# A change to a kernel

A Trainium2 kernel in raw Bass. Each change is traced through the code before it is run; then its result is given, and at the end why.

## The inputs

From the reference program:

~~~python
D_MODEL = 2048
BATCH = 1
SEQ = 512
DEPTH = 1
GRID_W = 64
HEAD_DIM = 128
MIX_WIDTH = D_MODEL
NA_WIDTH = MIX_WIDTH // 2
DA_WIDTH = MIX_WIDTH - NA_WIDTH
NA_HEADS = NA_WIDTH // HEAD_DIM
DA_HEADS = DA_WIDTH // HEAD_DIM
DA_QK_DIM = HEAD_DIM // 2
NA_WIN_ROWS_MAX = 8
NA_WIN_COLS = 16
T5_BUCKETS = 32
T5_MAX_DIST = 128
D_FF = -(-8 * D_MODEL // (3 * 256)) * 256
Q_BLOCK = 128
EPS = 1e-6
PROJ_WIDTH = 3 * NA_WIDTH + 2 * DA_HEADS * 2 * DA_QK_DIM + DA_WIDTH
kernel_name = "hybrid_na_diffattn_adaln_block"
_drawn_inputs = setup_inputs
def setup_inputs(seed: int = 0) -> dict:
    key = jax.random.key(seed)
    ks = jax.random.split(key, 20)
    f32 = jnp.float32
    D = D_MODEL
    nrm = lambda k, shape, s: jax.random.normal(k, shape, f32) * s
    return {
        "x": nrm(ks[0], (BATCH, SEQ, D), 1.0),
        "c": nrm(ks[1], (BATCH, D), 1.0),
        "w_ada": nrm(ks[2], (DEPTH, D, 6 * D), 0.5 * D ** -0.5),
        "b_ada": nrm(ks[3], (DEPTH, 6 * D), 0.01),
        "norm1_g": 1.0 + nrm(ks[4], (DEPTH, D), 0.02),
        "w_in": nrm(ks[5], (DEPTH, D, PROJ_WIDTH), D ** -0.5),
        "na_rpb": nrm(ks[6], (DEPTH, NA_HEADS, 2 * NA_WIN_ROWS_MAX - 1, 2 * NA_WIN_COLS - 1), 0.5),
        "na_out_g": 1.0 + nrm(ks[7], (DEPTH, NA_WIDTH), 0.02),
        "da_lambda": nrm(ks[8], (DEPTH, 4, DA_QK_DIM), 0.1),
        "da_subln_g": 1.0 + nrm(ks[9], (DEPTH, HEAD_DIM), 0.02),
        "t5_table": nrm(ks[10], (T5_BUCKETS, DA_HEADS), 0.5),
        "w_out": nrm(ks[11], (DEPTH, MIX_WIDTH, D), MIX_WIDTH ** -0.5),
        "norm2_g": 1.0 + nrm(ks[12], (DEPTH, D), 0.02),
        "w_gate": nrm(ks[13], (DEPTH, D, D_FF), D ** -0.5),
        "w_up": nrm(ks[14], (DEPTH, D, D_FF), D ** -0.5),
        "w_down": nrm(ks[15], (DEPTH, D_FF, D), D_FF ** -0.5),
        "final_g": 1.0 + nrm(ks[16], (D,), 0.02),
    }
def setup_inputs(seed=0):
    import zlib
    import numpy as np
    out = dict(_drawn_inputs(seed))
    spreads = {}
    factors = {'b_ada': 3.978,
     'norm1_g': 8.0,
     'na_out_g': 8.0,
     'da_lambda': 5.745,
     'da_subln_g': 8.0,
     't5_table': 2.825,
     'norm2_g': 8.0,
     'final_g': 2.906}
    for name, (base, spread) in spreads.items():
        noise = np.random.default_rng([zlib.crc32(name.encode()), seed]).standard_normal(out[name].shape)
        drawn = base * np.exp(spread * noise) if base else spread * noise
        out[name] = __import__('jax').numpy.asarray(drawn.astype(out[name].dtype))
    for name, factor in factors.items():
        out[name] = (out[name] * factor).astype(out[name].dtype)
    return out
~~~

## The kernel

This version passes the check below. Parts that the changes do not touch are left out, as marked.

~~~python
import math
from contextlib import ExitStack
import numpy as np
import concourse.bass as bass
from concourse import mybir
from concourse.alu_op_type import AluOpType as ALU
F32 = mybir.dt.float32
F32R = mybir.dt.float32r
ACT = mybir.ActivationFunctionType
AX = mybir.AxisListType
P = 128
D = 2048
S = 512
KT = D // P
# ... lines 15 to 33 left out
PW = HALF * P
PH = 7
HS = S // 2
# ... lines 37 to 43 left out
LAM_INIT = 0.8 - 0.6 * math.exp(-0.3 * 0)
BIG = 1e30
LAG = 1
BW = 2 * (NAH - 1) * GW
RAW_A, RAW_B = 6, 4
FIRST = 2
KA, KB = 8, 7
# ... lines 51 to 57 stand in the diff
assert HEAD0 + 4 * NK == 6 * NK
AO = 8
ADA = {"na4": (6, -6), "da4": (4, 48 - 4 * (NAH + 1))}
ADA_O = 72
MIX_POOL = 8
MLP0 = WO0 + 2 * KT
STR0 = MLP0 + 4 * NPL
# ... lines 65 to 85 left out
def layer(nc, x, c, w_ada, b_ada, norm1_g, w_first, w_in, rpb, na_g, lam_p, sub_g, t5, w_out, norm2_g, w_gu, w_down,
          final_g, out):
    ctx = ExitStack()
    with ctx:
        def sb(name, cols, dt=F32, parts=P):
            return ctx.enter_context(nc.sbuf_tensor(name, [parts, cols], dt))
        def sem(name):
            return ctx.enter_context(nc.semaphore(name))
# ... lines 94 to 99 left out
        X = sb("X", KT * S)
# ... lines 101 to 103 left out
        raw = sb("raw", RAW_A * PW)
# ... lines 105 to 112 left out
        ones = sb("ones", P)
# ... lines 114 to 158 left out
        V_lo = V_low[:, :]
        bias = att[:, 14 * S:14 * S + BW]
        na_rows = bias[:, 0:4 * SW].rearrange("p (r e) -> p r e", r=GR)
        na_mid, na_left, na_right = [bias[:, at * SW:(at + n) * SW] for at, n in ((4, 4), (8, 3), (11, 3))]
        PN_hi, PN_lo = split_att[:, 0:2 * S], split_att[:, 2 * S:4 * S]
        first = [att[:, 1024 * s:1024 * s + 1024] for s in range(8)]
        mod_rows = [att[:, 2048 * s:2048 * s + 2048] for s in range(4)]
# ... lines 166 to 172 stand in the diff
        f_d = nc.dram_tensor("f_d", [FT, P, S], F32, kind="Internal")
        keys_d = nc.dram_tensor("keys_d", [NK, P, S], F32, kind="Internal")
        PS = ctx.enter_context(nc.psum_tensor("PS", [P, 2 * S], F32))
        Pb = [bank("P0"), PS[:, 0:S]]
        Sb = [PS[:, S:2 * S], bank("S1")]
        Tb = [bank("T0"), bank("T1")]
        Ob = bank("O")
        Mb = bank("M")
        key_banks = (Pb[0], Pb[1], Sb[0], Sb[1], Tb[0], Tb[1], Ob, Mb)
        raw_in = [sem(f"raw_in{i}") for i in range(RAW_A)]
        hi_done, lo_done = sem("hi_done"), sem("lo_done")
        used = sem("used")
        ada_in = [sem("ada_in0"), sem("ada_in1")]
        first_in = [sem(f"first_in{i}") for i in range(8)]
        first_dot, ada_dot, kept = sem("first_dot"), sem("ada_dot"), sem("kept")
        mod_in = [sem(f"mod_in{i}") for i in range(4)]
        keys_in = [sem(f"keys_in{i}") for i in range(4)]
        key_out, key_in = sem("key_out"), sem("key_in")
        key_stored = [sem(f"key_stored{i}") for i in range(8)]
        mod_dot, s1_made, xn_made = sem("mod_dot"), sem("s1_made"), sem("xn_made")
# ... lines 193 to 206 stand in the diff
        q_high, k_high, v_high, t_high = sem("q_high"), sem("k_high"), sem("v_high"), sem("t_high")
        q_out, k_out, v_out = sem("q_out"), sem("k_out"), sem("v_out")
        scored, biased, exped = sem("scored"), sem("biased"), sem("exped")
        inv_made, lam_part, probs = sem("inv_made"), sem("lam_part"), sem("probs")
        turned, turned_out = sem("turned"), sem("turned_out")
        v_turned, v_ready = sem("v_turned"), sem("v_ready")
        weighed, o_out = sem("weighed"), sem("o_out")
# ... lines 214 to 235 left out
        def w_parts(slot):
            if slot < 2:
                return W_hi[:, slot * PW:slot * PW + PW], W_lo[:, slot * PW:slot * PW + PW]
            return W2_hi[:, :], W2_lo[:, :]
        def form_parts(slot):
            if slot < 2:
                hi, lo = w_parts(slot)
                return hi.rearrange("p (k c) -> p k c", c=HS), lo.rearrange("p (k c) -> p k c", c=HS)
            c0 = (slot - 3) * 4 * S
            return [h[:, c0:c0 + 4 * S].rearrange("p (k c) -> p k c", c=S)[:, :, HS:S] for h in (H_hi, H_lo)]
        def raw_part(slot):
            return raw[:, slot * PW:slot * PW + PW]
# ... lines 248 to 314 left out
        T_DONE = 6 * HALF
        DONE = KT - 2
        BATCHES = (((0, 7), (7, DONE), (DONE, KT)), ((DONE, KT), (0, 5), (5, 10), (10, DONE)))
        def last_parts(q):
            if q < 2:
                return w_parts(q)
            c0 = (HALF + 2 * (q - 2)) * S
            return [h[:, c0:c0 + PW] for h in (H_hi, H_lo)]
        def token_half(k, h, n=1):
            return X[:, k * S:(k + n) * S].rearrange("p (t n) -> p t n", n=S)[:, :, h * HS:h * HS + HS]
# ... lines 325 to 333 left out
        KEY_SLOTS = (0, 1, 4, 5)
# ... lines 335 to 381 left out
        def _(sp):
            def load(slot, src, cols):
                sp.dma_start(raw[:, slot * PW:slot * PW + cols], src).then_inc(raw_in[slot], 16)
            def load_head(p, w, each):
                piece = w + 2 * (each == 4 and w >= 2)
                if isinstance(p, int) and p < FIRST:
                    half, c0 = piece % 2, (3 * p + piece // 2) * P
                    sp.dma_start(blocks(raw[:, w * PW:w * PW + PW]),
                                 w_first[HALF * half:HALF * half + HALF, :, c0:c0 + P].rearrange("k p c -> p k c"))\
# ... lines 391 to 393 left out
            def load_key(p):
                sp.dma_start(key_land, keys_d.ap()[bass.ds(p, 1)].rearrange("a p n -> (a p) n")).then_inc(key_in, 16)
            def load_ada(half, u):
                sp.dma_start(adar[:, half * 1024:half * 1024 + 1024],
                             w_ada[bass.ds(64 + u, 1)].rearrange("a p n -> (a p) n")).then_inc(ada_in[half], 16)
            def load_mod(i):
# ... lines 400 to 405 stand in the diff
                if k >= 4:
                    sp.wait_ge(lo_done, k - 3)
                r0 = KEY_SLOTS[k % 4] * PW
                sp.dma_start(blocks(raw[:, r0:r0 + 2 * P]),
                             w_first[k].rearrange("p (h w c) -> p h w c", h=2, w=3)[:, :, 1, :]).then_inc(keys_in[k % 4], 16)
                c0 = (k % HALF) * P
                rows = w_in[0:6 * (KA - FIRST)].rearrange("(h w) p c -> p h w c", w=6)
                sp.dma_start(blocks(raw[:, r0 + 2 * P:r0 + KA * P]), rows[:, :, 2 + k // HALF, c0:c0 + P])\
                    .then_inc(keys_in[k % 4], 16)
            def load_late(i):
# ... lines 416 to 420 left out
                load(slot, w_in[6 * (KA - FIRST + i // 2) + 2 + i % 2], PW)
            load_mod(0)
            sp.dma_start(X[:, 0:S], x[:, 0:S]).then_inc(x_first, 16)
            load_keys(0)
            sp.dma_start(X[:, S:2 * S], x[:, S:2 * S]).then_inc(x_in[0], 16)
            for k in range(1, KT):
# ... lines 427 to 429 left out
                if k % 2 and g < KT // 2:
                    sp.dma_start(X[:, 2 * g * S:2 * (g + 1) * S], x[:, 2 * g * S:2 * (g + 1) * S]).then_inc(x_in[g], 16)
# ... lines 432 to 480 left out
            def na_loads(p, na_next=True):
                u, dots = ada_of(p, "na4")
                def row(v):
# ... lines 484 to 487 left out
                row(0)
                row(1)
# ... lines 490 to 492 left out
                for v in range(1, 4):
                    next_head(p, 4, v, 4)
                    if v < 3:
                        row(v + 1)
                sp.wait_ge(k_out, p + 1)
                load_key(p + 1)
                for v in range(4, dots):
                    row(v)
# ... lines 501 to 507 left out
            for w in range(RAW_B):
                sp.wait_ge(lo_done, 6 * (NH - 1) + w + 1)
                load(w, w_out[PAIR_SRC[w]], PW)
            for j in range(4):
                sp.wait_ge(lo_done, WO0 + j + 1)
                load(j, w_out[4 + j], PW)
            def load_out_ada(i, v):
# ... lines 515 to 521 stand in the diff
                for v in range(AO):
                    if v < 4:
                        sp.wait_ge(lo_done, 4 * i + (WO0 + v + 1))
                        load(v, w_out[bass.ds(4 * i + (4 + v), 1)].rearrange("a p n -> (a p) n"), PW)
                    sp.wait_ge(first_dot, AO * i + (v + 1 - AO))
                    load_out_ada(i + 1, v)
            for j in range(4):
# ... lines 529 to 548 left out
            def load_tiles(slot, i, m0, t0, n):
                done = 0
                while done < n:
                    ch, k = divmod(t0 + done, FC)
                    some = min(n - done, FC - k)
                    sp.dma_start(raw[:, slot * PW + done * P:slot * PW + (done + some) * P],
# ... lines 555 to 628 left out
        def _(pe):
# ... lines 630 to 635 left out
            def piece(n, slot, bank, src_hi, src_lo, kts, last_k, between=()):
                pe.wait_ge(lo_done, n + 1)
                for j, k in enumerate(kts):
                    if j in between:
                        between[j]()
                    mm = tile(bank, w_parts(slot), j, src_hi, src_lo, k, k == 0, k == last_k)
                mm.then_inc(used, 1)
            def pair(n, banks, ready, between1=(), between2=(), order1=PAIR1):
                for order, slots, n1, between in ((order1, (0, 2), n, between1), (PAIR2, (1, 2), n + 2, between2)):
                    seen = set()
                    for i, (b, k) in enumerate(order):
# ... lines 647 to 653 left out
                        mm = tile(banks[b], w_parts(slots[b]), k % HALF, H_hi, H_lo, k, k == 0, k == KT - 1)
# ... lines 655 to 658 left out
            def scores(a, kind, q):
# ... lines 660 to 668 left out
                cols = slice(q * P, q * P + P)
                keys = slice(NA_FROM[q] * SW, (NA_FROM[q] + NA_WIDTH[q]) * SW)
# ... lines 671 to 674 left out
            def da_scores(a, t0, q):
# ... lines 676 to 682 left out
                cols = slice(q * P, q * P + P)
                for m in range(2):
                    r = slice(64 * m, 64 * m + 64)
# ... lines 686 to 708 left out
            def weigh_na(a, g):
# ... lines 710 to 714 left out
                def part(v, out, c0, first=False, last=False):
                    cols = slice(v * P, v * P + P)
                    if v == 0:
                        hi, lo = [x.rearrange("p (s n) -> p s n", n=P)[:, 0:8:7, :] for x in (PN_hi, PN_lo)]
                    else:
                        hi, lo = PN_hi[:, c0:c0 + 2 * P], PN_lo[:, c0:c0 + 2 * P]
# ... lines 721 to 737 left out
            def weigh(a, k):
# ... lines 739 to 744 left out
                cols = slice(k * P, k * P + P)
# ... lines 746 to 748 left out
            def head_sum(a):
                pe.wait_ge(o_sq, a - (NAH - 1))
                pe.matmul(Mb[:, :], ones[:, :], sq[:, 0:S], start=True, stop=True).then_inc(o_sum, 1)
# ... lines 752 to 756 left out
            def all_sum(n_added):
                pe.wait_ge(sq_added, n_added)
                pe.matmul(Mb[:, :], ones[:, :], sqacc[:, :], start=True, stop=True).then_inc(stat_made, 1)
            def head_piece(p, w, each, between=()):
                piece(piece_no(p, w, each), w % 2, Pb[(w // 2) % 2], H_hi, H_lo, half_kts(w % 2), KT - 1, between)
            def token_sum(n):
                pe.wait_ge(last_added, n)
                pe.matmul(Mb[:, :], ones[:, :], sqacc[:, :], start=True, stop=True).then_inc(stat_made, 1)
# ... lines 765 to 800 left out
                weigh(a, 0)
                turn_probs(a, 2)
                pe.wait_ge(q_out, p + 1)
                head_piece(p, 4, 6, {HALF // 2: lambda: (weigh(a, 1), turn_probs(a, 3))})
                weigh(a, 2)
                weigh(a, 3)
                head_piece(p, 5, 6, {2: lambda: (scores(p, "da", 0), scores(p, "da", 1)), 4: lambda: head_sum(a)})
# ... lines 808 to 822 stand in the diff
                mm.then_inc(used, 1)
            pe.wait_ge(sq_folded, KT // 2)
            pe.wait_ge(raw_kept, 1)
            pe.matmul(Pb[0][:, :], ones[:, :], rstd[:, :], start=True, stop=True).then_inc(sq_summed, 1)
            for j in range(KB):
                if j == 0:
                    pe.wait_ge(raw_kept, 2)
                elif j == 1:
                    pe.wait_ge(log_made, 1)
                else:
                    pe.wait_ge(key_out, KA + j - 1)
# ... lines 834 to 877 left out
            def column(src, k0, c0, step):
                return [[a[:, (k0 + j) * step + c0:(k0 + j) * step + c0 + HS] for a in src[0:2]] for j in range(HALF)]
# ... lines 880 to 882 left out
            def form(f, a, bank, rhs, start=True, reopen=False, low_first=False, shift=0, first=False, ready=None):
# ... lines 884 to 886 left out
                for part in ("lo", "hi") if low_first else ("hi", "lo"):
                    pe.wait_ge(hi_done if part == "hi" else lo_done, made)
# ... lines 889 to 922 left out
            def down_pair(c, i, banks, banks_free, where, order=ORDER, f_wait=None):
                for q, (h, b) in enumerate(order):
# ... lines 925 to 930 left out
                    wh, wl = w_parts(q % 2)
# ... lines 932 to 949 left out
            for n, (i, h, b) in enumerate(ENDING):
# ... lines 951 to 953 left out
                bank, (wh, wl) = (Tb if i % 2 else OM)[b], w_parts(n % 2)
# ... lines 955 to 992 left out
            def sum_first_half():
                pe.wait_ge(last_added, 3)
                pe.matmul(half_cols(half_banks[0], 0), ones[:, :], half_cols(sqacc, 0), start=True, stop=True)\
# ... lines 996 to 1018 left out
            pe.matmul(half_cols(half_banks[1], 1), ones[:, :], half_cols(sqacc, 1), start=True, stop=False)
            pe.wait_ge(last_sq, 5)
            pe.matmul(half_cols(half_banks[1], 1), ones[:, :], half_squares[1][1], start=False, stop=True)\
                .then_inc(stat_made, 1)
        @block.scalar
        def _(act):
            def split(n, slot, raw_slot, count, cols=PW, slot_free=2):
# ... lines 1026 to 1028 left out
                act.activation(w_parts(slot)[0][:, 0:cols], raw[:, raw_slot * PW:raw_slot * PW + cols],
                               ACT.Copy).then_inc(hi_done, 1)
# ... lines 1031 to 1040 left out
            def take_out(p, w, each, views, what, scale):
                act.wait_ge(used, piece_no(p, w, each) + 1)
                act.activation(*views, ACT.Copy, scale=scale).then_inc(what, 1)
            def take_q(p, each, kind):
                take_out(p, 1, each, q_views(kind, q_hi, Pb[0][:, :]), q_high, -q_scale(kind))
            def take_v4(p, kind):
                if kind == "na":
# ... lines 1048 to 1050 left out
                    act.activation(dst[:, 0], src[:, last], ACT.Copy).then_inc(v_part, 1)
# ... lines 1052 to 1054 left out
            def take_turned_na(a, g):
# ... lines 1056 to 1058 left out
                act.activation(PN_hi[:, g * S:g * S + S], Tb[g][:, :], ACT.Copy).then_inc(t_high, 2)
            def take_turned(a, k):
# ... lines 1061 to 1063 left out
                act.activation(PT[k % 2][0], Tb[k % 2][:, :], ACT.Copy).then_inc(t_high, 1)
            def take_v_high(a):
                act.wait_ge(v_turned, a + 1)
                act.activation(V_hi, Mb[:, :], ACT.Copy).then_inc(v_high, 1)
# ... lines 1068 to 1088 left out
            def token_root(n):
                act.wait_ge(x_new, KT if n == 3 else KT * (UPDATES + 1))
                act.activation(sq[:, 0:S], X[:, (KT - 1) * S:], ACT.Square).then_inc(last_sq, 1)
# ... lines 1092 to 1095 left out
            def take_key(p):
                act.wait_ge(key_in, 16 * p + 16)
                act.activation(k_hi, key_land, ACT.Copy).then_inc(k_high, 1)
# ... lines 1099 to 1136 left out
            def last_step(p, a):
# ... lines 1138 to 1164 left out
                exp(p, "da", 0)
                exp(p, "da", 1)
                for k in range(3, 6):
                    mix_high(k)
                take_out(p, 5, 6, (vT, Pb[0][:, :]), v_out, 1.0)
                o_rooted(a)
                for k in range(6, HALF):
# ... lines 1172 to 1178 stand in the diff
                for dst, src in ((gsub, sub_g), (gn2, norm2_g), (gfin, final_g), (gna, na_g)):
                    act.dma_start(dst[:, :], src).then_inc(par_in, 16)
                act.dma_start(lams[:, :], lam_p.partition_broadcast(P)).then_inc(par_in, 16)
            def x_landed(k):
                if k < 2:
                    act.wait_ge((x_first, x_in[0])[k], 16)
                else:
                    act.wait_ge(x_in[k // 2], 16)
            def h_high(k):
                act.wait_ge(s1_made, k + 1)
                act.activation(H_hi[:, k * S:k * S + S], X[:, k * S:k * S + S], ACT.Identity, scale=s1[:, k:k + 1])\
                    .then_inc(h_hi, 1)
            def square(k):
                g = k // 2
                if g >= 2:
                    act.wait_ge(sq_folded, max(1, g - 2))
                act.activation(sq_pair[g % 2][:, (k % 2) * S:(k % 2) * S + S], X[:, k * S:k * S + S], ACT.Square).then_inc(sq_made, 1)
            act.preload_act_table_set("silu_and_others")
# ... lines 1197 to 1213 stand in the diff
                split(KT + i, i % 2, LATE_SLOTS[i % 4], 16 * (i // 4 + 1))
            def keep_raw(e):
                act.wait_ge(bank_made, e + 1)
                act.wait_ge(sq_folded, KT // 2 - 1)
                act.activation(*key_views("na", key_stage[e], key_banks[e][:, :]), ACT.Copy).then_inc(raw_kept, 1)
            def scale_x(k):
                xk = X[:, k * S:k * S + S]
                act.activation(xk, xk, ACT.Identity, scale=s1[:, k:k + 1]).then_inc(x_scaled, 1)
            def shift_high(k):
                act.wait_ge(xn_made, k // 4 + 1)
                act.activation(H_hi[:, k * S:k * S + S], X[:, k * S:k * S + S], ACT.Identity, bias=mod[:, k:k + 1])\
# ... lines 1225 to 1234 left out
            act.wait_ge(lam_dot, 2)
            act.activation(lexp[:, :], ldot[:, :], ACT.Exp).then_inc(lam_exp, 1)
            split_head(0, 0, 4)
            act.wait_ge(mod_ready, 2)
# ... lines 1239 to 1298 left out
            def t_high_half(u):
                for i, t in enumerate((T1, T3, T2, T4)):
                    act.wait_ge(t_step, 6 * u + 3 + i)
                    act.activation(t[0][:, u * HS:u * HS + HS], t[2][:, u * HS:u * HS + HS], ACT.Copy).then_inc(t_hi, 1)
            def split_form(f, a, what, value, free, slots=FORM_SLOT):
                act.wait_ge(what, value)
                act.wait_ge(used, free)
                act.activation(form_parts(slots[a])[0], raw_form(FORM_RAW[a]), ACT.Copy).then_inc(hi_done, 1)
# ... lines 1307 to 1325 left out
            def keep_p1(f, first):
# ... lines 1327 to 1329 left out
                act.activation(p1s, Pb[0][:, 0:S], ACT.Copy).then_inc(p1_kept, 1)
            def keep_11(f):
                act.wait_ge(used, form_no(f, 6))
                act.wait_ge(f_made, f)
                act.activation(gate_a, Pb[0][:, HS:S], ACT.Copy).then_inc(b_kept, 1)
# ... lines 1335 to 1359 left out
            def tile_high(parts):
                act.activation(parts[0], parts[2], ACT.Copy).then_inc(f_hi, 1)
# ... lines 1362 to 1374 left out
            def t_high_down(u):
                for i, t in enumerate((T1, T3, T2, T4)):
                    act.wait_ge(t_step, T_DONE + 4 * u + 1 + i)
                    act.activation(t[0][:, u * HS:u * HS + HS], t[2][:, u * HS:u * HS + HS], ACT.Copy).then_inc(t_hi, 1)
# ... lines 1379 to 1415 left out
            def keep_p1_down(f):
                act.wait_ge(used, form_no(f, 1, SHIFT))
                act.wait_ge(c12_made, 2 * f - 2 * NPL)
                act.activation(p1s, Pb[0][:, 0:S], ACT.Copy).then_inc(p1_kept, 1)
# ... lines 1420 to 1455 left out
            act.preload_act_table_set("natural_log_exp_and_others")
            def with_gain(k):
                act.wait_ge(sq_added, k + (NAH + KT))
                xk = X[:, bass.ds(k * S, S)]
                act.activation(xk, xk, ACT.Identity, scale=gfin[:, bass.ds(k, 1)]).then_inc(x_scaled, 1)
            def split_last(q):
# ... lines 1462 to 1464 left out
                act.activation(last_parts(q)[0][:, 0:PCOLS], raw[:, slot * PW:slot * PW + PCOLS], ACT.Copy)\
                    .then_inc(hi_done, 1)
# ... lines 1467 to 1489 left out
        def _(dve):
            def split(n, slot, raw_slot, cols=PW):
                dve.wait_ge(hi_done, n + 1)
                hi, lo = w_parts(slot)
                dve.tensor_tensor(lo[:, 0:cols], raw[:, raw_slot * PW:raw_slot * PW + cols], hi[:, 0:cols].bitcast(F32),
                                  ALU.subtract).then_inc(lo_done, 1)
            def split_head(p, w, each):
                split(piece_no(p, w, each), w % 2, w)
            def dot(wt, acc, count_sem):
                half = acc % 2
                dve.tensor_tensor_reduce(wt, wt, csb[:, half * 1024:half * 1024 + 1024], 1.0, 0.0, ALU.mult, ALU.add,
# ... lines 1501 to 1554 left out
            def take_v(a):
                dve.wait_ge(v_high, a + 1)
                dve.tensor_tensor(V_lo, Mb[:, :], V_hi.bitcast(F32), ALU.subtract).then_inc(v_ready, 1)
            def turned_low(a, k):
                dve.wait_ge(t_high, 4 * a + (k + 1))
                hi, lo = PT[k % 2]
                dve.tensor_tensor(lo, Tb[k % 2][:, :], hi.bitcast(F32), ALU.subtract).then_inc(turned_out, 1)
            def turned_low_na(a, g):
                dve.wait_ge(t_high, 4 * a + 2 * g + 2)
                at = slice(g * S, g * S + S)
                dve.tensor_tensor(PN_lo[:, at], Tb[g][:, :], PN_hi[:, at].bitcast(F32), ALU.subtract).then_inc(turned_out, 2)
            def q_low(a, bank, kind):
# ... lines 1567 to 1571 left out
                dve.scalar_tensor_tensor(lo, q, -q_scale(kind), hi, ALU.mult, ALU.subtract).then_inc(q_out, 1)
            def k_low(a, src):
                dve.wait_ge(k_high, a + 1)
                dve.tensor_tensor(k_lo[:, :], src, k_hi.bitcast(F32), ALU.subtract).then_inc(k_out, 1)
            def take_o(a, kind):
                if kind == "na":
                    dve.wait_ge(weighed, 4 * a + 4)
                    dst = X[:, bass.ds(a * S, S)].rearrange("p (r c) -> p r c", r=GR)
                    dve.tensor_copy(dst, Ob[:, :].rearrange("p (c r) -> p r c", r=GR)[:, ::-1, ::-1]).then_inc(o_out, 1)
                    return
                dst = blocks(X[:, bass.ds(a * S, S)])
# ... lines 1583 to 1687 left out
            def na_scale(ks):
                for k in ks:
                    xk = X[:, k * S:k * S + S]
                    dve.scalar_tensor_tensor(xk, xk, gna[:, k:k + 1], sqacc[:, :], ALU.mult, ALU.mult)\
                        .then_inc(na_scaled, 1)
            def add_mod(lo, hi, done):
                halves = modp[:, 2 * lo:2 * hi].rearrange("p (n h) -> p n h", h=2)
                dve.tensor_tensor(mod[:, lo:hi], halves[:, :, 0], halves[:, :, 1], ALU.add).then_inc(mod_ready, 1)
                dve.wait_ge(mod_ready, done + 1)
                dve.tensor_tensor(mod[:, lo:hi], mod[:, lo:hi], bT[:, lo:hi], ALU.add).then_inc(mod_ready, 1)
                dve.wait_ge(mod_ready, done + 2)
            dve.memset(ones[:, :], 1.0).then_inc(const_ready, 1)
            dve.memset(nmax[:, :], 0.0).then_inc(const_ready, 1)
            dve.memset(eps[:, :], EPS).then_inc(const_ready, 1)
            dve.wait_ge(par_in, 16 * 2)
            dve.tensor_scalar(mod[:, KT:2 * KT], bT[:, KT:2 * KT], 1.0, None, ALU.add).then_inc(mod_ready, 1)
            dve.wait_ge(mod_ready, 1)
            def mod_row(i):
                dve.wait_ge(mod_in[i % 4], 16 * (i // 4 + 1))
                col = KT + i if i < KT else i - KT
                dve.tensor_tensor_reduce(mod_rows[i % 4], mod_rows[i % 4], csb[:, :], 1.0, 0.0, ALU.mult, ALU.add,
                                         modp[:, col:col + 1]).then_inc(mod_dot, 1)
            def scale_column(k):
                dve.wait_ge(mod_dot, k + 1)
                dve.tensor_scalar(s1[:, k:k + 1], modp[:, KT + k:KT + k + 1], mod[:, KT + k:KT + k + 1], gn1[:, k:k + 1],
                                  ALU.add, ALU.mult).then_inc(s1_made, 1)
            def h_low(k):
                dve.wait_ge(h_hi, k + 1)
                dve.scalar_tensor_tensor(H_lo[:, k * S:k * S + S], X[:, k * S:k * S + S], s1[:, k:k + 1],
                                         H_hi[:, k * S:k * S + S].bitcast(F32), ALU.mult, ALU.subtract).then_inc(h_ready, 1)
            def add_squares(g):
                dve.wait_ge(sq_made, 2 * g + 2)
                if g == 1:
                    dve.tensor_tensor(sq_total, sq_pair[0], sq_pair[1], ALU.add).then_inc(sq_folded, 1)
                else:
                    dve.wait_ge(sq_folded, g - 1)
                    dve.tensor_tensor(sq_total, sq_total, sq_pair[g % 2], ALU.add).then_inc(sq_folded, 1)
            def split_keys(k):
                dve.wait_ge(hi_done, k + 1)
# ... lines 1727 to 1734 stand in the diff
                                         st[:, half:half + 1]).then_inc(row_part, 1)
            dve.wait_ge(row_part, 2)
# ... lines 1737 to 1744 stand in the diff
                if k % 2 and k > 1:
                    add_squares(k // 2)
            dve.wait_ge(sq_folded, KT // 2 - 1)
            dve.tensor_tensor(rstd[:, :], sq_total[:, 0:S], sq_total[:, S:2 * S], ALU.add).then_inc(sq_folded, 1)
            def take_early_key(e):
                if e < 2:
                    dve.wait_ge(raw_kept, e + 1)
                    dve.wait_ge(root_made, 1)
                else:
                    dve.wait_ge(used, KT if e < KA else KT + 2 * (e - KA) + 2)
# ... lines 1755 to 1757 left out
                if e < NAH:
                    to, by = key_subs(stage_e, False), key_subs(rstd[:, :], True)
                    key = to if e < 2 else key_subs(key_banks[e][:, :], True)
                else:
                    to, by, key = stage_e, rstd[:, :], late_bank(e - KA)[:, :]
                dve.tensor_tensor(to, key, by, ALU.mult).then_inc(key_out, 1)
            def normalise_x(g):
                dve.wait_ge(x_scaled, 4 * g + 4)
                xs = X[:, 4 * g * S:4 * (g + 1) * S].rearrange("p (t n) -> p t n", n=S)
# ... lines 1767 to 1769 left out
            def shift_low(k):
                dve.wait_ge(shift_hi, k + 1)
                dve.scalar_tensor_tensor(H_lo[:, k * S:k * S + S], X[:, k * S:k * S + S], mod[:, k:k + 1],
                                         H_hi[:, k * S:k * S + S].bitcast(F32), ALU.add, ALU.subtract)\
# ... lines 1774 to 1783 left out
            dve.tensor_tensor(mod[:, 0:KT], modp[:, 0:KT], bT[:, 0:KT], ALU.add).then_inc(mod_ready, 1)
            dve.wait_ge(mod_ready, 2)
            dve.wait_ge(const_ready, 3)
            dve.tensor_copy(ones_r[:, :], ones[:, :]).then_inc(const_ready, 1)
            dve.wait_ge(par_in, 16 * 7)
            for m in range(2):
                dve.tensor_tensor_reduce(lams[:, 128 * m:128 * m + 64], lams[:, 128 * m:128 * m + 64], lams[:, 128 * m + 64:128 * m + 128],
                                         1.0, 0.0, ALU.mult, ALU.add, ldot[:, m:m + 1]).then_inc(lam_dot, 1)
# ... lines 1792 to 1794 left out
            split_head(0, 0, 4)
            for k in range(HALF):
                shift_low(k)
            split_head(0, 1, 4)
            take_early_key(NK - 1)
            for k in range(HALF, KT):
                shift_low(k)
# ... lines 1802 to 1809 stand in the diff
            split_head(1, 0, 4)
            na_step4(1, 0, "na", True)
            with dve.Fori(2, NAH) as p:
                na_step4(p, p - 1, "na")
            na_step4(NAH, NAH - 1, "da")
            da_step4(NAH + 1, NAH, False)
            with dve.Fori(NAH + 2, NK - 1) as p:
# ... lines 1817 to 1821 left out
            def mix_low(k):
                dve.wait_ge(mix_hi, k + 1)
                dve.tensor_tensor(H_lo[:, k * S:k * S + S], X[:, k * S:k * S + S],
                                  H_hi[:, k * S:k * S + S].bitcast(F32), ALU.subtract).then_inc(mix_ready, 1)
# ... lines 1826 to 1837 left out
            turned_low(last, 1)
            mix_low(10)
            split(WO0 + 3, 2, 3)
            mix_low(11)
            turned_low(last, 2)
            mix_low(12)
            turned_low(last, 3)
# ... lines 1845 to 1851 stand in the diff
            def update_x(m, bank, g0, n_used):
                dve.wait_ge(used, n_used)
# ... lines 1854 to 1860 stand in the diff
                def ada_out(v):
                    dve.wait_ge(first_in[v], 16 * i)
                    dot(first[v], v, first_dot)
                n = 4 * i + WO0
                final = isinstance(i, int) and i > 1
                split(n + 1, 1, 1)
                dve.wait_ge(kept, i + (heads_kept - 1))
                ada_out(0)
                ada_out(1)
                if final:
# ... lines 1871 to 1878 stand in the diff
                    ada_out(4)
                    split(n + 3, 1, 3)
                    ada_out(5)
                    ada_out(6)
                    ada_out(7)
                    split(n + 4, 0, 0)
                else:
# ... lines 1886 to 1895 left out
                if final:
                    split(MLP0 + 1, 2, 1)
                update_x(2 * i + 1, Tb[1], 2 * KT, n + 4)
            out_pair(1)
            with dve.Fori(2, KT // 2 - 1) as i:
                out_pair(i)
# ... lines 1902 to 1912 stand in the diff
                    dve.wait_ge(mlp_ready, k - 3)
                dve.scalar_tensor_tensor(E0[k % 4], X[:, k * S:k * S + S], s2[:, k:k + 1], rstd[:, :],
                                         ALU.mult, ALU.mult).then_inc(t_made, 1)
            def h2_low(k):
                dve.wait_ge(h2_hi, k + 1)
                dve.scalar_tensor_tensor(H_lo[:, k * S:k * S + S], E0[k % 4], mod[:, 3 * KT + k:3 * KT + k + 1],
                                         H_hi[:, k * S:k * S + S].bitcast(F32), ALU.add, ALU.subtract)\
# ... lines 1920 to 1930 left out
            def make_t(u):
                s0 = 6 * u
                half = slice(u * HS, u * HS + HS)
                for i, (dst, k) in enumerate(((Ea, u), (Eb, u + HALF))):
                    at = slice(k * S, k * S + S)
# ... lines 1936 to 1938 left out
                dve.tensor_tensor(T1[2][:, half], b11, b12, ALU.subtract).then_inc(t_step, 1)
                dve.wait_ge(t_step, s0 + 2)
                dve.tensor_tensor(T3[2][:, half], b22, b12, ALU.subtract).then_inc(t_step, 1)
                dve.wait_ge(t_step, s0 + 3)
                dve.tensor_tensor(T2[2][:, half], b22, T1[2][:, half], ALU.add).then_inc(t_step, 1)
                dve.wait_ge(t_step, s0 + 5)
                dve.tensor_tensor(T4[2][:, half], T2[2][:, half], b21, ALU.subtract).then_inc(t_step, 1)
            def t_low(u):
                half = slice(u * HS, u * HS + HS)
                for i, (hi, lo, full) in enumerate((T1, T3, T2, T4)):
                    dve.wait_ge(t_hi, 4 * u + i + 1)
                    dve.tensor_tensor(lo[:, half], full[:, half], hi[:, half].bitcast(F32), ALU.subtract).then_inc(t_lo, 1)
            def split_form(f, a, shift=0, first=False):
                dve.wait_ge(hi_done, SD0 + FIRST_NO[a] if first else split_no(f, a, shift))
                hi, lo = form_parts((FIRST_SLOT if first else FORM_SLOT)[a])
                dve.tensor_tensor(lo, raw_form(FORM_RAW[a]), hi.bitcast(F32), ALU.subtract).then_inc(lo_done, 1)
# ... lines 1955 to 1992 left out
            def u_2(f, shift=0):
                dve.wait_ge(used, form_no(f, 3, shift))
                dve.wait_ge(p1_kept, nth(f))
                dve.tensor_tensor(p1s, Tb[0][:, 0:S], p1s, ALU.subtract).then_inc(u_made, 1)
# ... lines 1997 to 1999 left out
            def u_3a(f, shift=0):
                dve.wait_ge(used, form_no(f, 4, shift))
                dve.wait_ge(u_made, 4 * f - (4 * NPL - 2))
                dve.tensor_tensor(u3, u2, Sb[1][:, 0:HS], ALU.subtract).then_inc(u_made, 1)
            def u_3b(f):
                dve.wait_ge(u_made, 4 * f - (4 * NPL - 3))
                dve.tensor_tensor(u3, u3, Sb[1][:, HS:S], ALU.subtract).then_inc(u_made, 1)
            def c_2(f, shift=0):
# ... lines 2008 to 2011 left out
                dve.tensor_tensor(up, u3.unsqueeze(1).broadcast_to([P, 2, HS]), part[:, :, 0, :], ALU.subtract)\
                    .then_inc(c2_made, 1)
                dve.wait_ge(c2_made, 2 * f - (2 * NPL - 1))
                dve.tensor_tensor(up, up, part[:, :, 1, :], ALU.subtract).then_inc(c2_made, 1)
# ... lines 2016 to 2018 left out
            def c_12a(f):
                dve.wait_ge(used, form_no(f, 7))
                dve.wait_ge(u_made, 4 * f - (4 * NPL - 4))
                dve.tensor_tensor(gate_b, Sb[0][:, 0:HS], u2, ALU.subtract).then_inc(c12_made, 1)
# ... lines 2023 to 2065 left out
            def tile_low(parts, n):
                dve.wait_ge(f_hi, n)
                dve.tensor_tensor(parts[1], parts[2], parts[0].bitcast(F32), ALU.subtract).then_inc(f_ready, 1)
# ... lines 2069 to 2081 left out
            def make_t_down(u):
                e, s0, half = stage(u), T_DONE + 4 * u, slice(u * HS, u * HS + HS)
                b11, b12, b21, b22 = [e[:, n * HS:n * HS + HS] for n in range(4)]
                dve.wait_ge(e_in[u % 2], 16 * (u // 2 + 1))
                dve.tensor_tensor(T1[2][:, half], b11, b12, ALU.subtract).then_inc(t_step, 1)
                dve.tensor_tensor(T3[2][:, half], b22, b12, ALU.subtract).then_inc(t_step, 1)
                dve.wait_ge(t_step, s0 + 1)
                dve.tensor_tensor(T2[2][:, half], b22, T1[2][:, half], ALU.add).then_inc(t_step, 1)
                dve.wait_ge(t_step, s0 + 3)
                dve.tensor_tensor(T4[2][:, half], T2[2][:, half], b21, ALU.subtract).then_inc(t_step, 1)
            def t_low_down(u):
                half = slice(u * HS, u * HS + HS)
                for i, (hi, lo, full) in enumerate((T1, T3, T2, T4)):
                    dve.wait_ge(t_hi, 4 * (HALF + u) + i + 1)
                    dve.tensor_tensor(lo[:, half], full[:, half], hi[:, half].bitcast(F32), ALU.subtract).then_inc(t_lo, 1)
# ... lines 2097 to 2156 left out
            def x_part(f, b, half):
                return X[:, bass.ds(f * (2 * S) + (b * S + half * HS - 2 * FT * S), HS)]
# ... lines 2159 to 2170 left out
            def c_12(f, first=False):
# ... lines 2172 to 2174 left out
                dve.tensor_tensor(gate_b, Sb[0][:, HS:S], u2, ALU.subtract).then_inc(c12_made, 1)
# ... lines 2176 to 2178 left out
            def x_2(f):
                dve.wait_ge(c2_made, 2 * f - (2 * NPL - 2))
                add_x(X[:, bass.ds(f * (2 * S) + (S - 2 * FT * S), S)], ftile, f, 1).then_inc(x_new, 1)
# ... lines 2182 to 2286 left out
            def split_last(q):
                dve.wait_ge(hi_done, down_no(1, HALF - 1, q) + 1)
                hi, lo = last_parts(q)
                slot = RAW_OF[BY_TILE[q]]
                dve.tensor_tensor(lo[:, 0:PCOLS], raw[:, slot * PW:slot * PW + PCOLS], hi[:, 0:PCOLS].bitcast(F32),
                                  ALU.subtract).then_inc(lo_done, 1)
# ... lines 2293 to 2333 left out
        def _(pool):
            small = raw[0:NAH, 2 * PW:3 * PW]
            rpb_rows = raw[0:NAH, 3 * PW:3 * PW + RR * RC]
            t5_cols = raw[0:NAH, 3 * PW + S:3 * PW + S + 32]
            zeros = raw[0:1, 3 * PW + S + 32:3 * PW + S + 32 + PAD]
# ... lines 2339 to 2387 left out
            def add_square(k, n):
                xk = X[:, bass.ds(k * S, S)]
# ... lines 2390 to 2409 left out
            def head_low(a):
                pool.wait_ge(o_sq, a - (NAH - 1))
                pool.tensor_tensor(sq_parts[:, S:2 * S], sq[:, S:2 * S], sq_parts[:, 0:S].bitcast(F32), ALU.subtract)\
# ... lines 2413 to 2419 left out
            pool.wait_ge(na_scaled, NAH)
            pool.memset(sqacc[:, :], 0.0).then_inc(acc_zero, 1)
            for k in range(MIX_POOL):
                pool.wait_ge(mix_hi, k + 1)
                pool.tensor_tensor(H_lo[:, k * S:k * S + S], X[:, k * S:k * S + S], H_hi[:, k * S:k * S + S].bitcast(F32),
                                   ALU.subtract).then_inc(mix_ready_p, 1)
# ... lines 2426 to 2432 stand in the diff
                add_square(m, m + NAH)
            def store_f(f):
                pool.wait_ge(f_made, f + 1)
                pool.dma_start(f_d.ap()[bass.ds(f, 1)].rearrange("a p n -> (a p) n"), ftile).then_inc(f_stored, 16)
            def load_stage(u):
                if u >= 2:
# ... lines 2439 to 2465 left out
def kernel(x, c, w_ada, b_ada, norm1_g, w_in, na_rpb, na_out_g, da_lambda, da_subln_g, t5_table, w_out, norm2_g,
# ... lines 2467 to 2476 left out
    arrays = {
        "x": np.asarray(x)[0].T.reshape(KT, P, S).transpose(1, 0, 2).reshape(P, KT * S),
        "c": np.asarray(c),
        "w_ada": np.asarray(w_ada[0]).T.reshape(6 * KT, P, 2, 1024).transpose(0, 2, 1, 3).reshape(12 * KT, P, 1024),
# ... lines 2481 to 2505 left out
~~~

## The check

Each version is built for the chip and then run in the instruction-level simulator with its race detector on. The run must end, and the outputs must be finite and agree with the reference within bounds. A version can fail by a data race, a semaphore race, a deadlock, NaN or inf, wrong values, a read of memory that it has not written, or a refusal by the build. The simulator fills memory that was never written with NaN and refuses most reads of bytes that still belong to an earlier tile.

## Change 1, to the kernel above

~~~diff
--- before.py
+++ after.py
@@ -51,7 +51,7 @@
 ROWS = (2, 1, 1, 1, 2, 1, 2, 1, 2, 1, 1, 1, 0, 0)
 OUT_AFTER = {1: (0, 1, 2), 2: (3, 4, 5), 3: (6, 7, 8), 5: (9,), 7: (10,), 9: (11,), 11: (12,), 13: (13,)}
 NORM_AFTER = {10: (0,), 12: (1, 2), 13: (3,)}
-WARM = 10
+WARM = 16
 NK = KA + KB
 HEAD0 = KT + 2 * KB
 WO0 = 6 * NH
@@ -166,7 +166,7 @@
         sq_pair = [sq[:, 0:2 * S], adar[:, 0:2 * S]]
         sq_total = gf[:, 0:2 * S]
         key_stage = [a[:, S * n:S * n + S] for a, some in ((adar, 4), (sq, 2), (gf, 2)) for n in range(some)]
-        c_at = X[0:1, (KT - 4) * S:KT * S]
+        c_at = X[0:P:P // 4, (KT - 1) * S:KT * S]
         key_land = raw[:, RAW_B * PW:RAW_B * PW + S]
         rpb_d = nc.dram_tensor("rpb_d", [2 * PAD + NAH * RR * RC], F32, kind="Internal")
         t5_d = nc.dram_tensor("t5_d", [NAH, 1024], F32, kind="Internal")
@@ -193,14 +193,15 @@
         c_spread, row_part, sq_folded = sem("c_spread"), sem("row_part"), sem("sq_folded")
         bank_made, raw_kept, x_scaled, x_first = sem("bank_made"), sem("raw_kept"), sem("x_scaled"), sem("x_first")
         shift_hi, h_shifted = sem("shift_hi"), sem("h_shifted")
-        c_in, x_in, par_in, xb_in = sem("c_in"), [sem(f"x_in{i}") for i in range(8)], sem("par_in"), \
-            [sem(f"xb_in{i}") for i in range(4)]
+        c_in, x_in, par_in = sem("c_in"), [sem(f"x_in{i}") for i in range(8)], sem("par_in")
+        xb_first, xb_in = sem("xb_first"), sem("xb_in")
+        half_hi, half_lo, row_in = sem("half_hi"), sem("half_lo"), sem("row_in")
         tab_in, tab_ready, tab_out = sem("tab_in"), sem("tab_ready"), sem("tab_out")
         const_ready, id_ready = sem("const_ready"), sem("id_ready")
         cs_ready = sem("cs_ready")
         sq_made, sq_summed = sem("sq_made"), sem("sq_summed")
         mod_ready, h_hi, h_ready = sem("mod_ready"), sem("h_hi"), sem("h_ready")
-        lam_dot, lam_exp, lam_ready = sem("lam_dot"), sem("lam_exp"), sem("lam_ready")
+        lam_dot, lam_exp = sem("lam_dot"), sem("lam_exp")
         log_made, root_made = sem("log_made"), sem("root_made")
         stat_made = sem("stat_made")
         last_sq, last_added = sem("last_sq"), sem("last_added")
@@ -400,6 +401,10 @@
                 if i >= 4:
                     sp.wait_ge(mod_dot, i - 3)
                 row = 2 * KT * (1 - i // KT) + 2 * (i % KT)
+                if i == 0:
+                    for j in range(2):
+                        sp.dma_start(mod_rows[0][:, j * 1024:j * 1024 + 1024], w_ada[row + j]).then_inc(mod_in[0] if j else row_in, 16)
+                    return
                 sp.dma_start(mod_rows[i % 4].rearrange("p (j c) -> p j c", j=2),
                              w_ada[row:row + 2].rearrange("j p c -> p j c")).then_inc(mod_in[i % 4], 16)
             def load_keys(k):
@@ -515,7 +520,7 @@
                 sp.dma_start(first[v], w_ada[bass.ds(AO * i + (64 + ADA_O - AO + v), 1)].rearrange("a p n -> (a p) n"))\
                     .then_inc(first_in[v], 16)
             sp.wait_ge(weighed, 4 * NH)
-            sp.wait_ge(xb_in[3], 16)
+            sp.wait_ge(xb_in, 48)
             for v in range(AO):
                 load_out_ada(1, v)
             with sp.Fori(1, KT // 2 - 1) as i:
@@ -808,15 +813,21 @@
             pe.wait_ge(const_ready, 1)
             pe.wait_ge(c_in, 16)
             for q in range(4):
-                pe.matmul(key_banks[q][:, :], ones[0:1, :], c_at[:, q * S:q * S + S], start=True, stop=True)\
+                row = slice(q * P // 4, q * P // 4 + 1)
+                pe.matmul(key_banks[q][:, :], ones[row, :], X[row, (KT - 1) * S:KT * S], start=True, stop=True)\
                     .then_inc(c_spread, 1)
+            for i in range(WARM):
+                pe.matmul(key_banks[4][:, 0:P], ones[:, :], ones[:, :], start=True, stop=True)
             pe.wait_ge(cs_ready, 4)
-            for i in range(WARM):
-                pe.matmul(key_banks[0][:, 0:P], ones[:, :], ones[:, :], start=True, stop=True)
+            pe.wait_ge(s1_made, 1)
+            for i in range(WARM // 2):
+                pe.matmul(key_banks[4][:, 0:P], ones[:, :], ones[:, :], start=True, stop=True)
             for k in range(KT):
-                pe.wait_ge(lo_done, k + 1)
                 pe.wait_ge(h_ready, k + 1)
+                pe.wait_ge(lo_done, k + 1) if k else pe.wait_ge(half_lo, 1)
                 for b in range(KA):
+                    if (k, b) == (0, KA // 2):
+                        pe.wait_ge(lo_done, 1)
                     mm = tile(key_banks[b], w_parts(k % 2), b, H_hi, H_lo, k, k == 0, k == KT - 1)
                     if k == KT - 1 and b < 2:
                         mm.then_inc(bank_made, 1)
@@ -1172,7 +1183,7 @@
                     mix_high(k)
             def mix_high(k):
                 act.activation(H_hi[:, k * S:k * S + S], X[:, k * S:k * S + S], ACT.Copy).then_inc(mix_hi, 1)
-            act.dma_start(c_at, c).then_inc(c_in, 16)
+            act.dma_start(c_at, c.rearrange("a (q n) -> (a q) n", q=4)).then_inc(c_in, 16)
             for dst, src in ((bT, b_ada), (gn1, norm1_g)):
                 act.dma_start(dst[:, :], src).then_inc(par_in, 16)
             def load_small():
@@ -1197,17 +1208,23 @@
             for q in range(4):
                 act.wait_ge(c_spread, q + 1)
                 act.activation(csb[:, q * S:q * S + S], key_banks[q][:, :], ACT.Silu).then_inc(cs_ready, 1)
-            act.preload_act_table_set("natural_log_exp_and_others")
             act.wait_ge(const_ready, 3)
             for k in range(KT):
                 act.wait_ge(keys_in[k % 4], 32 * (k // 4 + 1))
                 if k >= 2:
                     act.wait_ge(used, k - 1)
                 r0 = KEY_SLOTS[k % 4] * PW
-                act.activation(w_parts(k % 2)[0], raw[:, r0:r0 + PW], ACT.Copy).then_inc(hi_done, 1)
+                if k == 0:
+                    for c0 in (0, S):
+                        act.activation(w_parts(0)[0][:, c0:c0 + S], raw[:, r0 + c0:r0 + c0 + S], ACT.Copy)\
+                            .then_inc(hi_done if c0 else half_hi, 1)
+                else:
+                    act.activation(w_parts(k % 2)[0], raw[:, r0:r0 + PW], ACT.Copy).then_inc(hi_done, 1)
                 x_landed(k)
                 h_high(k)
                 square(k)
+                if k == 0:
+                    act.preload_act_table_set("natural_log_exp_and_others")
                 if k == KT // 2:
                     load_small()
             def split_late(i):
@@ -1727,8 +1744,13 @@
                 hi, lo = w_parts(k % 2)
                 r0 = KEY_SLOTS[k % 4] * PW
                 dve.tensor_tensor(lo, raw[:, r0:r0 + PW], hi.bitcast(F32), ALU.subtract).then_inc(lo_done, 1)
-            dve.wait_ge(mod_in[0], 16)
+            def split_first(c0):
+                hi, lo = w_parts(0)
+                r0 = KEY_SLOTS[0] * PW + c0
+                dve.tensor_tensor(lo[:, c0:c0 + S], raw[:, r0:r0 + S], hi[:, c0:c0 + S].bitcast(F32), ALU.subtract)\
+                    .then_inc(lo_done if c0 else half_lo, 1)
             for half in range(2):
+                dve.wait_ge(mod_in[0] if half else row_in, 16)
                 dve.wait_ge(cs_ready, 2 * half + 2)
                 w = mod_rows[0][:, half * 1024:half * 1024 + 1024]
                 dve.tensor_tensor_reduce(w, w, csb[:, half * 1024:half * 1024 + 1024], 1.0, 0.0, ALU.mult, ALU.add,
@@ -1737,8 +1759,15 @@
             dve.tensor_tensor(modp[:, KT:KT + 1], st[:, 0:1], st[:, 1:2], ALU.add).then_inc(mod_dot, 1)
             scale_column(0)
             for k in range(KT):
-                split_keys(k)
-                h_low(k)
+                if k == 0:
+                    dve.wait_ge(half_hi, 1)
+                    split_first(0)
+                    h_low(0)
+                    dve.wait_ge(hi_done, 1)
+                    split_first(S)
+                else:
+                    split_keys(k)
+                    h_low(k)
                 if k + 1 < KT:
                     mod_row(k + 1)
                     scale_column(k + 1)
@@ -1802,8 +1831,8 @@
             split_head(0, 2, 4)
             dve.wait_ge(lam_exp, 1)
             dve.scalar_tensor_tensor(nlam[:, :], lexp[:, 1:2], LAM_INIT, lexp[:, 0:1], ALU.subtract, ALU.subtract)\
-                .then_inc(lam_ready, 1)
-            dve.wait_ge(lam_ready, 1)
+                .then_inc(mod_ready, 1)
+            dve.wait_ge(mod_ready, 3)
             split_head(0, 3, 4)
             q_low(0, Pb[0], "na")
             k_low(0, key_land)
@@ -1845,7 +1874,7 @@
             mix_low(13)
             mix_low(14)
             dve.wait_ge(kept, heads_kept)
-            add_mod(2 * KT, 3 * KT, 2)
+            add_mod(2 * KT, 3 * KT, 3)
             split(WO0 + 4, 0, 0)
             take_o(last, "da")
             mix_low(KT - 1)
@@ -1854,7 +1883,7 @@
                 xm = X[:, bass.ds(m * S, S)]
                 dve.scalar_tensor_tensor(xm, bank[:, :], mod[:, bass.ds(m + g0, 1)], xm, ALU.mult, ALU.add)\
                     .then_inc(x_new, 1)
-            dve.wait_ge(xb_in[0], 16)
+            dve.wait_ge(xb_first, 16)
             update_x(0, Pb[1], 2 * KT, WO0 + 3)
             update_x(1, Pb[0], 2 * KT, WO0 + 4)
             def out_pair(i):
@@ -1871,8 +1900,7 @@
                     ada_out(2)
                 split(n + 2, 0, 2)
                 if isinstance(i, int) and i == 1:
-                    for g in range(1, 4):
-                        dve.wait_ge(xb_in[g], 16)
+                    dve.wait_ge(xb_in, 48)
                 update_x(2 * i, Tb[0], 2 * KT, n + 2)
                 if final:
                     ada_out(3)
@@ -1902,11 +1930,11 @@
             out_pair(KT // 2 - 1)
             def modulation():
                 dve.wait_ge(kept, heads_kept + KT // 2 - 1)
-                add_mod(3 * KT, 6 * KT, 4)
+                add_mod(3 * KT, 6 * KT, 5)
                 dve.scalar_tensor_tensor(s2[:, :], mod[:, 4 * KT:5 * KT], 1.0, gn2[:, :], ALU.add, ALU.mult)\
                     .then_inc(mod_ready, 1)
                 split(MLP0 + 2, 1, 2)
-                dve.wait_ge(mod_ready, 7)
+                dve.wait_ge(mod_ready, 8)
             token_rstd(3, modulation)
             def scaled(k):
                 if k >= 4:
@@ -2426,7 +2454,7 @@
             for g in range(4):
                 pool.wait_ge(mix_ready_p, 4 * g + 4) if g < MIX_POOL // 4 else \
                     pool.wait_ge(mix_ready, 4 * g + 4 - MIX_POOL)
-                pool.dma_start(X[:, 4 * g * S:4 * (g + 1) * S], x[:, 4 * g * S:4 * (g + 1) * S]).then_inc(xb_in[g], 16)
+                pool.dma_start(X[:, 4 * g * S:4 * (g + 1) * S], x[:, 4 * g * S:4 * (g + 1) * S]).then_inc(xb_in if g else xb_first, 16)
             pool.wait_ge(acc_zero, 2)
             with pool.Fori(0, KT - 1) as m:
                 pool.wait_ge(x_new, m + 1)
~~~

### Trace

1. Hunks in order.
 - `WARM` goes from 10 to 16.
 - `c_at` becomes partitions 0, 32, 64, 96 of the last X tile.
 - Semaphores: four `xb_in[i]` and `lam_ready` go. `xb_first`, `xb_in`, `half_hi`, `half_lo`, `row_in` come. The net is 5 out, 5 in.
 - `load_mod(0)` becomes two DMAs, on `row_in` and `mod_in[0]`.
 - SP waits `xb_in` 48.
 - PE: four K=1 matmuls read other partitions, the warm matmuls move to `key_banks[4]`, there is a `s1_made` wait, and the first key tile waits in halves.
 - ACT: c is loaded in 4 rows, the k=0 split is halved, the table preload moves after `square(0)`.
 - DVE: `split_first`, split row waits, `nlam` counted on `mod_ready` with later counts shifted, and new xb waits.
 - Pool: xb increments move.

2. Loading c. `c.rearrange("a (q n) -> (a q) n", q=4)` on [1, 2048] gives [4, 512]. `X[0:P:P // 4, (KT - 1) * S:KT * S]` is rows 0, 32, 64, 96 by 512. The shapes agree. Is the partition step legal? The Trainium skill's SBUF page demands a one-row step in dim 0 of compute operands. This strided AP is used only by a DMA, with the step in the leading dim, and the DMA page's rule forbids only partition steps in later dims. Closed by `act.dma_start(c_at, ...)` being its only printed user.

3. Do the PE operands match? `row = slice(q * P // 4, q * P // 4 + 1)` gives 0:1, 32:33, 64:65, 96:97 for both `ones` and X, so lhsT is [1,128] and rhs [1,512] from the same partition. The Trainium skill's tensor engine page lists starts 0/32/64/96 as row tiles. Values: row q of c goes to bank q, and `csb[:, q * S:...]` reads bank q, so the order of c is kept. `ones` is whole after `const_ready` 1, X rows after `c_in` 16.

4. Row tiles in one bank? The four outputs go to `Pb[0]`, `PS[:,0:S]`, `PS[:,S:2S]`, `S1`: four different 2 KiB banks. The warm matmuls write `Tb[0]`, a fifth. ACT reading banks 0 to 3 with Silu during the warm-up therefore never meets a PE write in its bank. Real matmuls into banks 0 to 3 come only after `pe.wait_ge(cs_ready, 4)`. Bank 4 has no printed reader until the key sums; its k=0 tile starts with `k == 0` on the same engine, and PE matmuls complete in order. Warm data is discarded.

5. Could an x load overwrite c too early? The new place lies inside the old columns (KT-4 to KT), so only the load g=7 touches it. Lines 427 to 429 are left out, so the exact g is not seen. `load_mod(i)` with i >= 4 waits `mod_dot` i-3 on SP, and `mod_dot` 1 follows DVE's `cs_ready` 4, which follows ACT's `c_spread` 4. If g=7 is late in the sequence, it follows that chain; the old placement needed it at g=6 already.

6. `load_mod(0)`: row = 2*16 = 32. j=0 writes `mod_rows[0][:, 0:1024]` from `w_ada[32]` ([128,1024]) on `row_in`; j=1 writes 1024:2048 from `w_ada[33]` on `mod_in[0]`. DVE half 0 waits `row_in` 16, half 1 waits `mod_in[0]` 16, each before its read. Next use: `load_mod(4)` waits `mod_dot` 1 and adds 16, total 32; `mod_row(4)` waits 16*(1+1)=32. The counts hold, and no increment is in flight beside the first 16.

7. Halved first key tile. KA=8, so the tile is 1024 wide and S=512 is four blocks. ACT at c0=0 writes hi[0:512] and increments `half_hi`; at c0=512 it writes the rest and increments `hi_done` to 1. DVE `split_first(0)` after `half_hi` 1 reads raw[0:512], writes lo[0:512], increments `half_lo`. After `hi_done` 1, `split_first(S)`: r0=512, raw[512:1024] to lo[512:1024], `lo_done` 1. PE at k=0 waits `half_lo` 1 and runs b 0 to 3, then `(k, b) == (0, KA // 2)` waits `lo_done` 1 before b=4. The halves match provided `tile` takes block b at b*128; its body is left out, though its old use with eight banks points that way.

8. Is raw slot 0 refilled safely? `load_keys(4)` waits `lo_done` 1. DVE is strict FIFO per the Trainium skill, so the earlier half has finished reading; ACT's halves were waited by DVE through `half_hi` and `hi_done`. For k=1, `lo_done` 2 is from `split_keys(1)`; at k=2 ACT waits `used` 1; k=15 needs `lo_done` 16. The totals are those of before, so `split_late` numbering from KT stands.

9. Is there a cycle? DVE: dot, `scale_column(0)` gives `s1_made` 1, then `half_hi`, then `h_low(0)` waits `h_hi` 1. ACT produces both halves before `h_high(0)`, needing `keys_in[0]` 32, `x_first` and `s1_made` 1 only. PE's new `s1_made` wait depends on DVE work that needs nothing of PE past `c_spread`. PE then waits `h_ready` 1, then `half_lo`; both come from DVE without `used`. No loop.

10. Table set. Copy, Identity and Square for k=0 now run while the silu set was preloaded. The Trainium skill says copy and identity fill every set; it does not say so of Square by name, but states that the back end loads a set before any activation that needs one. The later Ln/Exp work follows the moved preload. No value depends on it in what is printed.

11. `mod_ready` recounted: 1 (scale base), 2 (shift), 3 (`nlam`, waited 3). `add_mod(..., 3)`: increment to 4, wait 4, increment to 5, wait 5. `add_mod(..., 5)`: 6, wait 6, 7, wait 7. `s2` makes 8, waited 8. ACT's printed wait is `mod_ready` 2, unaffected. All printed increments are DVE's, in order. Left-out lines may hold a wait on `mod_ready` or `lam_ready`; nothing printed shows one.

12. Reloaded x. Pool g=0 goes to `xb_first` 16; g=1,2,3 add 16 each to `xb_in`. Both waits ask for 48, the full sum, so the partial-count hazard of a shared DMA semaphore does not arise. `update_x(0)` and `update_x(1)` touch tiles 0 and 1, inside group 0 (tiles 0 to 3), after `xb_first`. `update_x(2)` in `out_pair(1)` is after `xb_in` 48. SP's wait is a superset of the old one, and Pool issued g=1,2 before g=3, so it cannot stall anew.

13. Weighing: every printed access is ordered and the counts agree. The riskiest new accesses are the K=1 matmuls at partitions 32 to 96, closed by `c_in` 16 and matching `row` slices, and the half-tile read at b=4, closed by `pe.wait_ge(lo_done, 1)`. What remains is a builder objection to partition 96 or a left-out user of a renamed semaphore. The forecast is a pass.

Verdict before the run: it passes the check (chance of passing: 84 in 100).

### Result

The version passed the check.

## Why change 1 passed

A near version failed with a semaphore race:

~~~text
SemaphoreRace: DVE (I-7354) waits for semaphore $122 mod_in0 >= 16, which can be met by SP (I-67) (incremented it to 16) and also by SP (I-68) (incremented it to 32): on hardware the wait may pass after either.
~~~

From that version to this one (the hunks that bear on the fault; 8 others are left out):

~~~diff
--- before.py
+++ after.py
@@ -195,5 +195,6 @@
         shift_hi, h_shifted = sem("shift_hi"), sem("h_shifted")
         c_in, x_in, par_in = sem("c_in"), [sem(f"x_in{i}") for i in range(8)], sem("par_in")
-        half_hi, half_lo = sem("half_hi"), sem("half_lo")
+        xb_first, xb_in = sem("xb_first"), sem("xb_in")
+        half_hi, half_lo, row_in = sem("half_hi"), sem("half_lo"), sem("row_in")
         tab_in, tab_ready, tab_out = sem("tab_in"), sem("tab_ready"), sem("tab_out")
         const_ready, id_ready = sem("const_ready"), sem("id_ready")
@@ -403,5 +404,5 @@
                 if i == 0:
                     for j in range(2):
-                        sp.dma_start(mod_rows[0][:, j * 1024:j * 1024 + 1024], w_ada[row + j]).then_inc(mod_in[0], 16)
+                        sp.dma_start(mod_rows[0][:, j * 1024:j * 1024 + 1024], w_ada[row + j]).then_inc(mod_in[0] if j else row_in, 16)
                     return
                 sp.dma_start(mod_rows[i % 4].rearrange("p (j c) -> p j c", j=2),
@@ -1720,5 +1721,5 @@
             dve.wait_ge(mod_ready, 1)
             def mod_row(i):
-                dve.wait_ge(mod_in[i % 4], 16 * (i // 4 + 1 + (i % 4 == 0)))
+                dve.wait_ge(mod_in[i % 4], 16 * (i // 4 + 1))
                 col = KT + i if i < KT else i - KT
                 dve.tensor_tensor_reduce(mod_rows[i % 4], mod_rows[i % 4], csb[:, :], 1.0, 0.0, ALU.mult, ALU.add,
@@ -1750,5 +1751,5 @@
                     .then_inc(lo_done if c0 else half_lo, 1)
             for half in range(2):
-                dve.wait_ge(mod_in[0], 16 * half + 16)
+                dve.wait_ge(mod_in[0] if half else row_in, 16)
                 dve.wait_ge(cs_ready, 2 * half + 2)
                 w = mod_rows[0][:, half * 1024:half * 1024 + 1024]
~~~

The easiest place to break is the split `load_mod(0)`. It issues two DMAs back to back, filling `mod_rows[0][:, 0:1024]` and `[:, 1024:2048]`, with nothing waiting between them. DVE reduces the first half before it needs the second.

In the near version both add 16 to `mod_in[0]`, and DVE waits for `16 * half + 16`. The message names that wait: `mod_in0 >= 16` can be met by SP (I-67) or SP (I-68), which are the two loads of this loop: theirs are the first two increments of `mod_in[0]`, to 16 and then to 32, and `load_mod(4)` comes third.

The rule comes from the message, and the Trainium skill's DMA page agrees: DMAs in flight together on one semaphore can fill each other's count, since each engine posts its own +1. The first half might then be read before it landed.

In the passing version, `.then_inc(mod_in[0] if j else row_in, 16)` gives each load its own counter, and `dve.wait_ge(mod_in[0] if half else row_in, 16)` waits on the matching one. Only one DMA can meet each wait. `mod_in[0]` still gets 16 from row 0, so the later `mod_row(4)` wait is 32. `load_mod(4)` is issued only after `mod_dot` 1, when both halves have been read, so its 16 cannot join the first.

On a chip. No chip run of this version is shown, and a pass in the simulator leaves that open.

The trace in hindsight. The forecast was right. Step 6 decided it: separate counters for the two loads, then 16 and 32 on `mod_in[0]`, with `load_mod(4)` behind `mod_dot` 1. Step 12 applied the same test to `xb_in`, where 48 is the full sum of three loads.

Step 9 says ACT needs "`keys_in[0]` 32, `x_first` and `s1_made` 1 only". It also passes `act.wait_ge(const_ready, 3)` and the four `c_spread` waits first. These come from DVE memsets and early matmuls, so there is still no cycle.

Steps 5, 7 and 11 leaned on left-out lines: g in the x loads, the body of `tile`, and other users of `lam_ready` or `mod_ready`. The pass settles these in the simulator; nothing shown says that it models table sets, so the doubt of step 10 stays open.

To carry over. When one DMA is split into two so that a consumer can start on the first half, and the second is ordered neither after the first nor after the wait for it, check that each half increments its own semaphore and that later waits on the old semaphore are recounted; an intermediate count on one that such DMAs share does not say which DMA has landed.
